# A change to a kernel

A Trainium2 kernel in raw Bass. Each change is traced through the code before it is run; then its result is given, and at the end why.

## The inputs

From the reference program:

~~~python
D_MODEL = 1024
BATCH = 1
SEQ = 512
DEPTH = 1
N_META = 16
EPS = 1e-6
NEG = -1e30
M_HEADS = 8
M_DQK = 64
M_DV = 128
M_CHUNK = 64
A_HEADS = 8
A_NOPE = 128
A_ROPE = 64
A_DV = 128
Q_LORA = 256
KV_LORA = 128
ROPE_THETA = 10000.0
Q_BLOCK = 128
N_EXPERTS = 32
TOP_K = 4
D_FF = 1024
SWIGLU_ALPHA = 1.702
SWIGLU_LIMIT = 7.0
MOE_BLOCK = 128
IN_SIZES = (M_HEADS * M_DQK, M_HEADS * M_DQK, M_HEADS * M_DV, M_HEADS * M_DV,
            2 * M_HEADS, 2 * M_HEADS, Q_LORA, KV_LORA, A_ROPE, 2 * D_MODEL)
D_IN = sum(IN_SIZES)
IN_OFFSETS = tuple(int(s) for s in np.cumsum(IN_SIZES)[:-1])
kernel_name = 'hybrid_mlstm_mla_moe_encoder'
_drawn_inputs = setup_inputs
def setup_inputs(seed: int = 0) -> dict:
    key = jax.random.key(seed)
    ks = jax.random.split(key, 22)
    f32 = jnp.float32
    def nrm(k, shape, scale):
        return jax.random.normal(k, shape, f32) * scale
    def gain(k, shape):
        return 1.0 + 0.02 * jax.random.normal(k, shape, f32)
    f_bias = jnp.linspace(3.0, 6.0, M_HEADS, dtype=f32)[None, None, :]
    return {
        'x': nrm(ks[0], (BATCH, SEQ, D_MODEL), 1.0),
        'meta_tokens': nrm(ks[1], (N_META, D_MODEL), 1.0),
        'norm_mix': gain(ks[2], (DEPTH, D_MODEL)),
        'w_in': nrm(ks[3], (DEPTH, D_MODEL, D_IN), D_MODEL ** -0.5),
        'm_b_i': nrm(ks[4], (DEPTH, 2, M_HEADS), 0.1),
        'm_b_f': f_bias + nrm(ks[5], (DEPTH, 2, M_HEADS), 0.1),
        'm_norm': gain(ks[6], (DEPTH, M_HEADS, M_DV)),
        'w_m_proj': nrm(ks[7], (DEPTH, M_HEADS * M_DV, D_MODEL), (M_HEADS * M_DV) ** -0.5),
        'a_w_uq': nrm(ks[8], (DEPTH, Q_LORA, A_HEADS, A_NOPE + A_ROPE), Q_LORA ** -0.5),
        'a_w_ukv': nrm(ks[9], (DEPTH, KV_LORA, A_HEADS, A_NOPE + A_DV), KV_LORA ** -0.5),
        'a_norm_q': gain(ks[10], (DEPTH, Q_LORA)),
        'a_norm_kv': gain(ks[11], (DEPTH, KV_LORA)),
        'w_a_proj': nrm(ks[12], (DEPTH, A_HEADS * A_DV, D_MODEL), (A_HEADS * A_DV) ** -0.5),
        'w_out': nrm(ks[13], (DEPTH, D_MODEL, D_MODEL), D_MODEL ** -0.5),
        'norm_ffn': gain(ks[14], (DEPTH, D_MODEL)),
        'w_router': nrm(ks[15], (DEPTH, D_MODEL, N_EXPERTS), D_MODEL ** -0.5),
        'b_router': nrm(ks[16], (DEPTH, N_EXPERTS), 0.01),
        'w1': nrm(ks[17], (DEPTH, N_EXPERTS, D_MODEL, 2 * D_FF), D_MODEL ** -0.5),
        'b1': nrm(ks[18], (DEPTH, N_EXPERTS, 2 * D_FF), 0.01),
        'w2': nrm(ks[19], (DEPTH, N_EXPERTS, D_FF, D_MODEL), D_FF ** -0.5),
        'b2': nrm(ks[20], (DEPTH, N_EXPERTS, D_MODEL), 0.01),
        'norm_final': gain(ks[21], (D_MODEL,)),
    }
def setup_inputs(seed=0):
    import zlib
    import numpy as np
    out = dict(_drawn_inputs(seed))
    spreads = {}
    factors = {'m_b_i': 22.425,
     'a_norm_q': 5.521,
     'a_norm_kv': 4.253,
     'b1': 21.918,
     'b2': 25.136,
     'norm_final': 7.527,
     'm_norm': 6.429,
     'norm_ffn': 2.782,
     'b_router': 3.472}
    for name, (base, spread) in spreads.items():
        noise = np.random.default_rng([zlib.crc32(name.encode()), seed]).standard_normal(out[name].shape)
        drawn = base * np.exp(spread * noise) if base else spread * noise
        out[name] = __import__('jax').numpy.asarray(drawn.astype(out[name].dtype))
    for name, factor in factors.items():
        out[name] = (out[name] * factor).astype(out[name].dtype)
    return out
~~~

## The kernel

This version passes the check below. Parts that the changes do not touch are left out, as marked.

~~~python
import numpy as np
from contextlib import ExitStack
import concourse.bass as bass
from concourse import mybir
F32 = mybir.dt.float32
BF16 = mybir.dt.bfloat16
I32 = mybir.dt.int32
ALU = mybir.AluOpType
ACT = mybir.ActivationFunctionType
AX = mybir.AxisListType
P = 128
D = 1024
KT = D // P
T = 512
META = 16
MT = T // P
TK = T + META
H = 8
PAIRS = H // 2
DQK, DV = 64, 128
NOPE, ROPE, ADV = 128, 64, 128
QL, KVL = 256, 128
E = 32
TOPK = 4
FF = 1024
BANK = 512
SLOT = 2048
SLOTS = 12
NEG = -1e30
EPS = 1e-6
C_Q, C_K, C_V, C_O = 0, 512, 1024, 2048
C_IF, C_CQ, C_CKV, C_KR, C_G = 3072, 3104, 3360, 3488, 3552
C_MISC = C_G - C_IF
CAP = 96
TT = CAP // 32
QR = D // 4
NQ = 18
MAXOVER = T * TOPK // (CAP + 1)
OVW = 24
SPARE = CAP
ROUND = 12582912.0
AT_H, AT_END = MT + 1, 2 * MT + 1
ACT_ML, DVE_ML, DVE_AT, DVE_MX = 24, 41, 21, 2
K_ID, K_ONE, K_MF, K_MB, K_US, K_IO, K_EPS, K_HALF, K_QTR, K_END = 0, 128, 256, 384, 512, 640, 672, 673, 674, 676
def constant_tables():
# ... lines 46 to 61 left out
    rope = np.stack([np.tile(cos, (4, 1)), np.concatenate([-sin, sin, -sin, sin])], 1)
# ... lines 63 to 69 left out
    def __init__(self, eng, sem, start=0, per=None):
        self.eng, self.sem, self.start, self.per, self.n = eng, sem, start, per, 0
    def did(self, ins):
        ins.then_inc(self.sem, 1)
        self.n += 1
    def settle(self):
        self.eng.wait_ge(self.sem, self.start + self.n)
    def alone(self, ins):
        self.did(ins)
        self.settle()
    def end(self):
        assert self.per is None or self.per == self.n, (self.per, self.n)
        return self.n
def program(nc, x, meta, norm_mix, w_in, m_b_i, m_b_f, m_norm, w_m_proj, w_uq, w_ukv, a_norm_q,
            a_norm_kv, w_a_proj, w_out, norm_ffn, w_router, b_router, w1, b1, w2, b2, norm_final,
            c_table, c_rope, c_pair, c_spare, out):
    with ExitStack() as ctx:
        build(ctx, nc, x, meta, norm_mix, w_in, m_b_i, m_b_f, m_norm, w_m_proj, w_uq, w_ukv,
              a_norm_q, a_norm_kv, w_a_proj, w_out, norm_ffn, w_router, b_router, w1, b1, w2, b2,
              norm_final, c_table, c_rope, c_pair, c_spare, out)
def build(ctx, nc, x, meta, norm_mix, w_in, m_b_i, m_b_f, m_norm, w_m_proj, w_uq, w_ukv, a_norm_q,
          a_norm_kv, w_a_proj, w_out, norm_ffn, w_router, b_router, w1, b1, w2, b2, norm_final,
          c_table, c_rope, c_pair, c_spare, out):
    def sb(name, cols, dt=F32, rows=P):
        return ctx.enter_context(nc.sbuf_tensor(name, [rows, cols], dt))
    def sem(name):
        return ctx.enter_context(nc.semaphore(name))
    def dram(name, shape, dt):
        return nc.dram_tensor(name, shape, dt, kind="Internal").ap()
    def view(t, at, *dims):
        n = 1
        for d in dims:
            n *= d
        v = t[:, at:at + n]
        if len(dims) == 2:
            v = v.rearrange("p (a b) -> p a b", a=dims[0])
        elif len(dims) == 3:
            v = v.rearrange("p (a b c) -> p a b c", a=dims[0], b=dims[1])
        return v
    ct = sb("ct", K_END)
    ident, ones = ct[:, K_ID:K_ID + P], ct[:, K_ONE:K_ONE + P]
    mask_f, mask_b = ct[:, K_MF:K_MF + P], ct[:, K_MB:K_MB + P]
    before = ct[:, K_US:K_US + P]
# ... lines 113 to 118 left out
    uT = view(uT_sb, 0, KT, TK)
    hm_sb = sb("hm_sb", H * T)
    hmT = view(hm_sb, 0, H, T)
# ... lines 122 to 131 left out
    def col(*dims):
        n = 1
        for d in dims:
            n *= d
        at_small[0] += n
        assert at_small[0] <= 1800, at_small
        return view(small, at_small[0] - n, *dims)
    g_mix = col(KT)
    g_q, g_kv = col(2), col(1)
    g_m = col(H)
# ... lines 142 to 147 left out
    g_pair = col(2)
# ... lines 149 to 152 left out
    PS = ctx.enter_context(nc.psum_tensor("PS", [P, 8, BANK], F32))
    m_dram = dram("m_dram", [64, T], F32)
    dve_steps, act_steps, pool_steps = sem("dve_steps"), sem("act_steps"), sem("pool_steps")
# ... lines 156 to 168 left out
    pe_q, pe_k, pe_v, pe_s, pe_o, pe_pv, pe_t = map(sem, ("pe_q", "pe_k", "pe_v", "pe_s", "pe_o", "pe_pv", "pe_t"))
    diag_ready, decay_ready, q_ready, k_ready, v_ready, s_used, oexp_ready, o_used = map(
        sem, ("diag_ready", "decay_ready", "q_ready", "k_ready", "v_ready", "s_used", "oexp_ready", "o_used"))
    pv_used, hss_ready, hrs_ready, h_ready, t_used = map(sem, ("pv_used", "hss_ready", "hrs_ready", "h_ready", "t_used"))
# ... lines 173 to 213 left out
    def slot(n):
        return n * SLOT
# ... lines 216 to 229 left out
    wv_s, wo_s = view(ring, slot(1), KT, 2 * DV), view(ring, slot(2), KT, 2 * DV)
    DEC = 9 * T
    def dec_f(hh, j):
        return view(ring, slot(3) + hh * DEC + j * T, T)
    def dec_b(hh, j):
        return view(ring, slot(3) + hh * DEC + (5 + j) * T, T)
    def diagonal(hh, d):
        at = slot(3) + hh * DEC + d * 5 * T
        return view(ring, at, MT, T + P)[:, :, 0:P]
    m_bc = view(ring, slot(8), 2, 2, T)
    v_sb = view(ring, slot(9), MT + 1, 2, DV + 1)
    qT, kT = view(ring, slot(10), T), view(ring, slot(10) + T, TK)
    o_sb = view(ring, slot(11), 2, T)
    h_sb = view(ring, slot(11) + 2 * T, 2, MT, DV)
# ... lines 244 to 286 left out
    CHUNK_SLOT = [0, 1, 2, 3, 8, 9, 10, 11, 4, 5, 6, 7]
# ... lines 288 to 291 left out
    def bank(b):
        return PS[:, b, :]
    def group(pe, out, pairs):
        for n, (w, r) in enumerate(pairs):
            last = nc.tensor.matmul(out, w, r, start=n == 0, stop=n == len(pairs) - 1)
        return last
    def passed(eng):
        eng.sem_inc(waits_passed, 1)
    def overflow(eng):
        eng.wait_ge(table_ready, 1)
        return eng.value_load(over_i[0:1, 2 * OVW:2 * OVW + 1], min_val=0, max_val=MAXOVER)
    block = ctx.enter_context(nc.Block())
    @block.sync
    def _(sp):
# ... lines 306 to 312 left out
        def load_ml(i, again):
            if again:
                sp.wait_ge(pe_k, i)
            sp.dma_start(wq_s, win[:, :, bass.ds(i * P + C_Q, P)]).then_inc(ml_w[0], 16)
            sp.dma_start(wk_s, win[:, :, bass.ds(i * P + C_K, P)]).then_inc(ml_w[0], 16)
            if again:
                sp.wait_ge(pe_v, i)
            sp.dma_start(wv_s, win[:, :, bass.ds(i * (2 * DV) + C_V, 2 * DV)]).then_inc(ml_w[1], 16)
            if again:
                sp.wait_ge(pe_o, i * 2)
            sp.dma_start(wo_s, win[:, :, bass.ds(i * (2 * DV) + C_O, 2 * DV)]).then_inc(ml_w[2], 16)
        load_ml(0, False)
        with sp.Fori(1, PAIRS) as i:
            load_ml(i, True)
        sp.wait_ge(pe_k, PAIRS)
        def load_at(i, again):
            if again:
                sp.wait_ge(pe_av2, i)
            for k in range(2):
                for c, w0, w in ((0, 0, NOPE), (2 * NOPE, NOPE, ROPE)):
                    sp.dma_start(w_q[:, k, c:c + 2 * w].rearrange("p (h n) -> p h n", h=2),
                                 wuq[:, k, bass.ds(i * 2, 2), w0:w0 + w]).then_inc(at_w, 16)
            sp.dma_start(w_kv, wukv[:, bass.ds(i * (2 * (NOPE + ADV)), 2 * (NOPE + ADV))]).then_inc(at_w, 16)
        load_at(0, False)
        with sp.Fori(1, PAIRS) as i:
            load_at(i, True)
        sp.wait_ge(t_used, H + 1)
        sp.dma_start(w_g[0], win[:, :, C_G:C_G + P]).then_inc(gx_w[0], 16)
        sp.dma_start(w_g[1], wmp[:, :, 0:P]).then_inc(gx_w[1], 16)
# ... lines 342 to 348 left out
        def load_w1(k, e):
            sp.dma_start(w1_c[k].rearrange("p c n -> p (c n)"),
                         w1v[:, bass.ds(e, 1), k, :].rearrange("p e n -> p (e n)")).then_inc(chunk_in[k], 16)
        def load_w2(c, e):
            sp.dma_start(w2_c[c], w2v[:, bass.ds(e, 1), 2 * c:2 * c + 2, :].rearrange("p e k n -> p (e k) n")).then_inc(chunk_in[8 + c], 16)
        def load_b1(n, e):
            for j in range(4):
                sp.dma_start(b1_bc[n][32 * j:32 * j + 32], b1_cols[bass.ds(e, 1), :, j, :].rearrange("e c n -> (e c) n").partition_broadcast(32)).then_inc(b1_in[n], 16)
        def load_up(i, n, e):
            for k in range(KT):
                if k < KT - 1:
                    sp.wait_ge(w1_used, i * (KT - 1) + (k + 2 - KT))
                else:
                    sp.wait_ge(pe_hid, i)
                load_w1(k, e)
                if k == 0:
                    load_b1(n, e)
        def load_down(i, e):
            for c in range(4):
                if c < 3:
                    sp.wait_ge(w2_used, i * 3 + (c - 2))
                else:
                    sp.wait_ge(pe_y, i)
                load_w2(c, e)
# ... lines 373 to 385 left out
        with sp.If(over > 0):
            with sp.Fori(0, over) as n:
# ... lines 388 to 390 left out
                for j in range(4):
                    sp.dma_start(tab_ov[32 * j:32 * j + 32], tab_by[:, bass.ds(first, TT), bass.ds(expert, 1), :].rearrange("p q e v -> p q (e v)")).then_inc(tabo_in, 16)
                load_up(n + E, 0, expert)
                load_down(n + E, expert)
# ... lines 395 to 403 left out
    def _(pool):
        st = Steps(pool, pool_steps)
        with nc.allow_non_contiguous_dma(reason="small vectors turned to columns"):
            pool.dma_start(g_mix, norm_mix.rearrange("(k p) -> p k", p=P)).then_inc(small_in, 16)
            pool.dma_start(g_q, a_norm_q.rearrange("(k p) -> p k", p=P)).then_inc(small_in, 16)
            pool.dma_start(g_kv, a_norm_kv.rearrange("(k p) -> p k", p=P)).then_inc(small_in, 16)
            pool.dma_start(g_m, m_norm.rearrange("h p -> p h")).then_inc(small_in, 16)
            st.alone(nc.gpsimd.memset(gate_bias, 0.0))
            for d in range(2):
# ... lines 413 to 436 left out
        pool.wait_ge(m_stored, 16)
        nc.gpsimd.memset(v_sb[:, :, :, DV:DV + 1], 1.0).then_inc(ones_ready, 1)
        with pool.Fori(0, PAIRS) as i:
            st = Steps(pool, pool_steps, i * 2 + base, 2)
# ... lines 441 to 444 left out
            for hh in range(2):
# ... lines 446 to 448 left out
                nc.gpsimd.tensor_tensor(hrs[:, hh, :], hrs[:, hh, :], half_bc, ALU.pow).then_inc(hrs_ready, 1)
            pool.wait_ge(decay_ready, i * 2 + 2)
            st.end()
        base += 2 * PAIRS
# ... lines 453 to 463 left out
        st = Steps(pool, pool_steps, base_p)
# ... lines 465 to 491 left out
        def gather(n, idx):
            for t in range(TT):
                pool.indirect_dma_start(out=xg[n][:, t, :], out_offset=None, in_=xt_dram,
                                        in_offset=bass.IndirectOffsetOnAxis(ap=idx[:, t:t + 1], axis=0)).then_inc(xg_in[n], 16)
        def add_rows(n, idx):
            for t in range(TT):
                pool.indirect_dma_start(out=acc_dram, out_offset=bass.IndirectOffsetOnAxis(ap=idx[:, t:t + 1], axis=0),
                                        in_=y_sb[n][:, t, :], in_offset=None, compute_op=ALU.add).then_inc(y_out[n], 16)
        def gather_expert(n, e, at, again=True):
            if again:
                pool.wait_ge(pe_tx, e * 2 - 2)
                passed(pool)
            nc.gpsimd.tensor_copy(idx_g[n].unsqueeze(2), idx4[:, :, bass.ds(e, 1)]).then_inc(idx_ready, 1)
            pool.wait_ge(idx_ready, at)
            passed(pool)
            gather(n, idx_g[n])
        def add_expert(n, e, at, again=True):
            pool.wait_ge(y_ready, e + 2)
            if again:
                pool.wait_ge(y_out[1 - n], (e + n) * 24)
            passed(pool)
            nc.gpsimd.tensor_copy(idx_s[n].unsqueeze(2), idx4[:, :, bass.ds(e, 1)]).then_inc(idx_ready, 1)
            pool.wait_ge(idx_ready, at)
            passed(pool)
            add_rows(n, idx_s[n])
# ... lines 517 to 544 left out
    def _(act):
        st = Steps(act, act_steps)
        for m in range(MT + 1):
            r = P if m < MT else META
            src = xs[:, m, :] if m < MT else meta_sb[0:META, :]
            act.wait_ge(x_tile_in[m], 16)
            act.wait_ge(sumsq_x, m)
            nc.scalar.activation(junk[0:r, 0:D], src, ACT.Square, accum_out=ss[0:r, m:m + 1]).then_inc(sumsq_x, 1)
        act.wait_ge(sumsq_x, MT + 1)
        act.wait_ge(minus_abs, 1)
        st.alone(nc.scalar.activation(g_tmp[64:128, :], g_tmp[64:128, :], ACT.Exp))
        nc.scalar.activation(g_tmp[64:128, :], g_tmp[64:128, :], ACT.Ln, bias=ct[64:128, K_ONE:K_ONE + 1]).then_inc(soft_ready, 1)
        act.wait_ge(m_ready, 1)
        nc.scalar.activation(g_tmp[0:64, :], g_tmp[0:64, :], ACT.Exp, scale=-1.0).then_inc(em_rows, 1)
        act.wait_ge(pe_cq, 1)
        for n in range(2):
            nc.scalar.activation(junk[:, n * T:(n + 1) * T], bank(6 + n), ACT.Square).then_inc(sq_ready, 1)
        act.wait_ge(pe_ckv, 1)
        nc.scalar.activation(junk[:, 2 * T:3 * T], bank(0), ACT.Square).then_inc(sq_ready, 1)
        act.wait_ge(if_used, 1)
        nc.scalar.activation(junk[:, 3 * T:3 * T + META], PS[:, 5, 16:32], ACT.Square).then_inc(sq_ready, 1)
        act.wait_ge(pe_sum, 1)
        nc.scalar.activation(root[:, 0:T], bank(3), ACT.Sqrt, scale=1.0 / QL, bias=eps_col).then_inc(root_ready, 1)
        act.wait_ge(pe_sum, 2)
        nc.scalar.activation(root[:, T:2 * T], bank(4), ACT.Sqrt, scale=1.0 / KVL, bias=eps_col).then_inc(root_ready, 1)
        act.wait_ge(pe_sum, 3)
        nc.scalar.activation(root[:, 2 * T:2 * T + META], PS[:, 3, 0:META], ACT.Sqrt, scale=1.0 / KVL, bias=eps_col).then_inc(root_ready, 1)
        act.wait_ge(gates_ready, 1)
        act.dma_start(m_dram[:, :], nm_nat[0:64, META:TK]).then_inc(m_stored, 16)
        base = st.end()
        with act.Fori(0, PAIRS) as i:
            st = Steps(act, act_steps, i * ACT_ML + base, ACT_ML)
            act.wait_ge(ml_m, i * 64 + 64)
            for hh in range(2):
                act.wait_ge(diag_ready, i * 16 + (8 * hh + 8))
                for j in range(MT - 1):
                    st.did(nc.scalar.activation(dec_f(hh, j)[:, (j + 1) * P:T], m_bc[:, hh, 0, (j + 1) * P:T], ACT.Exp, bias=a_pair[:, j, 0, hh:hh + 1]))
                for j in range(1, MT):
                    st.did(nc.scalar.activation(dec_b(hh, j)[:, 0:j * P], m_bc[:, hh, 1, 0:j * P], ACT.Exp, bias=a_pair[:, j, 1, hh:hh + 1]))
                st.did(nc.scalar.activation(dec_f(hh, MT)[0:META, :], m_bc[0:META, hh, 0, :], ACT.Exp, bias=a_pair[0:META, MT, 0, hh:hh + 1]))
                st.did(nc.scalar.activation(diagonal(hh, 0), diagonal(hh, 0), ACT.Exp))
                nc.scalar.activation(diagonal(hh, 1), diagonal(hh, 1), ACT.Exp).then_inc(decay_ready, 1)
                if hh == 0:
                    act.wait_ge(pe_q, i + 1)
                    nc.scalar.mul(qT, bank(0), DQK ** -0.5).then_inc(q_ready, 1)
            for hh in range(2):
                act.wait_ge(pe_o, i * 2 + (hh + 1))
                nc.scalar.activation(o_sb[:, hh, :], bank((7, 0)[hh]), ACT.Exp, scale=-1.0).then_inc(oexp_ready, 1)
                act.wait_ge(pv_used, i * 2 + (hh + 1))
                for m in range(MT):
                    st.alone(nc.scalar.activation(junk2[:, 0:DV], h_sb[:, hh, m, :], ACT.Square, accum_out=hss[:, hh, m:m + 1]))
                act.sem_inc(hss_ready, 1)
            act.wait_ge(t_used, i * 2 + 3)
            st.end()
        base += ACT_ML * PAIRS
        with act.Fori(0, PAIRS) as i:
            act.wait_ge(pe_aq, i * 2 + 1)
            for hh in range(2):
                nc.scalar.copy(qn[:, hh, :], bank(hh)).then_inc(aq_ready, 1)
            act.wait_ge(pe_ak, i + 1)
            for hh in range(2):
                nc.scalar.copy(kn[:, hh, 0:T], bank(4 + hh)).then_inc(ak_ready, 1)
            for n in range(2 * MT + 2):
                if n < 2 * MT:
                    act.wait_ge(max_ready, i * 8 + (n + 1))
                    if n >= 3:
                        act.wait_ge(pe_pt, i * 8 + (n - 2))
                    s2 = PS[:, 2 * (n % 2):2 * (n % 2) + 2, :].rearrange("p a b -> p (a b)")[:, 0:TK]
                    nc.scalar.activation(pr[:, n % 3, :], s2, ACT.Exp, bias=neg_max[:, n:n + 1], scale=(NOPE + ROPE) ** -0.5,
                                         accum_out=row_sum[:, n:n + 1]).then_inc(exp_ready, 1)
                if n > 1:
# ... lines 616 to 621 left out
        def gates(j, more):
            for n in range(4):
                act.wait_ge(pe_g, j * 4 + (n + 1))
                if n % 2 == 0:
                    act.wait_ge(mix_ready, j + 1)
                    nc.scalar.activation(sg[:, n // 2, :], bank(n), ACT.Sigmoid).then_inc(sig_ready, 1)
                if more:
                    src = (win, wmp, win, wap)[n]
                    at = (C_G, 0, C_G + D, 0)[n]
                    act.dma_start(w_g[n], src[:, :, bass.ds(j * P + (at + P), P)]).then_inc(gx_w[n], 16)
        with act.Fori(0, KT - 1) as j:
            gates(j, True)
        gates(KT - 1, False)
        st = Steps(act, act_steps, base)
# ... lines 636 to 644 left out
        act.wait_ge(ex_in, 1)
        nc.scalar.activation(ex, ex, ACT.Exp).then_inc(ex_ready, 1)
        act.wait_ge(pe_gT, 1)
        nc.scalar.copy(gT[0:E, :], PS[0:E, 2, :]).then_inc(gT_ready, 1)
        def turned_x(e, n):
            for h in range(2):
                act.wait_ge(pe_tx, e * 2 + (h + 1))
                nc.scalar.copy(xgT[n].rearrange("p (j h) (t c) -> p h t j c", h=2, t=TT)[:, h],
                               bank(3 + h)[:, 0:TT * P].rearrange("p (t j c) -> p t j c", t=TT, j=4)).then_inc(xgT_ready, 1)
        def turned_act(e):
            for h in range(2):
                act.wait_ge(pe_ta, e * 2 + (h + 1))
                nc.scalar.copy(actT.rearrange("p (j h) (t c) -> p h t j c", h=2, t=TT)[:, h],
                               bank(6 + h)[:, 0:TT * P].rearrange("p (t j c) -> p t j c", t=TT, j=4)).then_inc(actT_ready, 1)
        def sigmoid(e):
            act.wait_ge(g_ready, e + 1)
            nc.scalar.activation(s_sb, g_sb, ACT.Sigmoid, scale=1.702).then_inc(s_ready, 1)
        def y_rows(e, n, stored):
            act.wait_ge(pe_y, e + 1)
            if stored is not None:
                act.wait_ge(y_out[n], stored)
            nc.scalar.copy(y_sb[n], PS[:, 3:3 + TT, 0:QR]).then_inc(y_ready, 1)
# ... lines 667 to 673 left out
        for e in range(2):
# ... lines 675 to 677 left out
            y_rows(e, e, None)
        with act.Fori(1, E // 2 - 1) as i:
            for n in range(2):
                turned_act(i * 2 + n)
# ... lines 682 to 689 left out
        over = overflow(act)
        with act.If(over > 0):
            with act.Fori(0, over) as n:
                turned_x(n + E, 0)
                sigmoid(n + E)
# ... lines 695 to 697 left out
            act.wait_ge(x_tile_in[m], 32)
            act.wait_ge(sumsq_x, AT_END + m)
            nc.scalar.activation(sq_junk, xs[:, m, :], ACT.Square, accum_out=ss[:, m:m + 1]).then_inc(sumsq_x, 1)
    @block.vector
    def _(dve):
        st = Steps(dve, dve_steps)
        def scale(i, hh):
            dve.wait_ge(hrs_ready, i * 2 + (hh + 1))
            r = hrs[:, hh, :].unsqueeze(2).broadcast_to([P, MT, DV])
            nc.vector.tensor_tensor(h_sb[:, hh], h_sb[:, hh], r, ALU.mult).then_inc(h_ready, 1)
        def gated(i, hh):
            dve.wait_ge(pe_t, i * 2 + (hh + 1))
            nc.vector.scalar_tensor_tensor(hmT[:, bass.ds(i * 2 + hh, 1), :], bank(1 + hh).unsqueeze(1), g_pair[:, hh:hh + 1],
                                           o_sb[:, hh:hh + 1, :], ALU.mult, ALU.mult).then_inc(t_used, 1)
        def turned(m, g):
            c, w = (m * P, P) if m < MT else (T, META)
            src = bank(2 * (m % 2) + g)[:, 0:4 * w].rearrange("p (a b) -> p a b", a=4)
            gain = g_mix[:, 4 * g:4 * g + 4].unsqueeze(2).broadcast_to([P, 4, w])
            dve.wait_ge(pe_ut, 2 * m + g + 1)
            nc.vector.tensor_tensor(uT[:, 4 * g:4 * g + 4, c:c + w], src, gain, ALU.mult).then_inc(ut_ready, 1)
        for m in range(MT + 1):
            r = P if m < MT else META
            src = xs[:, m, :] if m < MT else meta_sb[0:META, :]
            dve.wait_ge(rstd_ready, m + 1)
            dve.wait_ge(x_tile_in[m], 16)
# ... lines 723 to 777 left out
        dve.sem_inc(low_used, 1)
        dve.wait_ge(pe_gt, 1)
        st.did(nc.vector.tensor_copy(a_col[:, 0:MT, :], bank(6)[:, 0:MT * 64].rearrange("p (a b) -> p a b", a=MT)))
        st.did(nc.vector.tensor_copy(a_col[0:META, MT, :], PS[0:META, 6, MT * 64:(MT + 1) * 64]))
        st.did(nc.vector.tensor_copy(em_col, bank(7)[:, 0:MT * 64].rearrange("p (a b) -> p a b", a=MT)))
        st.settle()
        dve.sem_inc(misc_done, 1)
        base = st.end()
        for s in (t_used, ao_ready, mix_ready):
            dve.sem_inc(s, 1)
        a_by = a_col.rearrange("p m (d g) -> p m d g", d=2)
        em_by = em_col.rearrange("p m (d g) -> p m d g", d=2)
        with dve.Fori(0, PAIRS) as i:
            st = Steps(dve, dve_steps, i * DVE_ML + base, DVE_ML)
            st.did(nc.vector.tensor_copy(a_pair[:, 0:MT], a_by[:, 0:MT, :, bass.ds(i * 2, 2)]))
            st.did(nc.vector.tensor_copy(a_pair[0:META, MT], a_by[0:META, MT, :, bass.ds(i * 2, 2)]))
            st.did(nc.vector.tensor_copy(em_pair, em_by[:, :, :, bass.ds(i * 2, 2)]))
            st.did(nc.vector.tensor_copy(g_pair, g_m[:, bass.ds(i * 2, 2)]))
            st.settle()
            dve.wait_ge(ml_m, i * 64 + 64)
            for hh in range(2):
                for d, msk in enumerate((mask_f, mask_b)):
                    for j in range(MT):
                        dst = (dec_f, dec_b)[d](hh, j)[:, j * P:(j + 1) * P]
                        nc.vector.scalar_tensor_tensor(dst, m_bc[:, hh, d, j * P:(j + 1) * P], a_pair[:, j, d, hh:hh + 1], msk,
                                                       ALU.add, ALU.min).then_inc(diag_ready, 1)
            dve.wait_ge(pe_k, i + 1)
            st.did(nc.vector.tensor_copy(kT[:, 0:T], bank(1)))
            nc.vector.tensor_copy(kT[:, T:TK], PS[:, 2, 0:META]).then_inc(k_ready, 1)
            dve.wait_ge(pe_v, i + 1)
            for n in range(2):
                st.did(nc.vector.tensor_copy(v_sb[:, 2 * n:2 * n + 2, :, 0:DV], bank(3 + n).rearrange("p (a b c) -> p a b c", a=2, b=2)))
            nc.vector.tensor_copy(v_sb[0:META, MT, :, 0:DV], PS[0:META, 2, 256:512].rearrange("p (b c) -> p b c", b=2)).then_inc(v_ready, 1)
            for hh in range(2):
                dve.wait_ge(decay_ready, i * 2 + (hh + 1))
                for j in range(MT + 1):
                    n = hh * (MT + 1) + j
                    dve.wait_ge(pe_s, i * 10 + (n + 1))
                    s = bank(5 + n % 2)
                    if j < MT:
                        f, b = dec_f(hh, j)[:, j * P:T], dec_b(hh, j)[:, 0:(j + 1) * P]
                        st.did(nc.vector.tensor_tensor(f, s[:, j * P:T], f, ALU.mult))
                        nc.vector.tensor_tensor(b, s[:, 0:(j + 1) * P], b, ALU.mult).then_inc(s_used, 1)
                    else:
                        f = dec_f(hh, j)[0:META, :]
                        nc.vector.tensor_tensor(f, s[0:META, :], f, ALU.mult).then_inc(s_used, 1)
            def output_gate(hh):
                dve.wait_ge(oexp_ready, i * 2 + (hh + 1))
                st.alone(nc.vector.tensor_scalar(o_sb[:, hh, :], o_sb[:, hh, :], 1.0, None, ALU.add))
                nc.vector.reciprocal(o_sb[:, hh, :], o_sb[:, hh, :]).then_inc(o_used, 1)
            output_gate(0)
            for hh in range(2):
                dve.wait_ge(pe_pv, i * 2 + (hh + 1))
                pv = PS[:, MT * hh:MT * (hh + 1), 0:2 * (DV + 1)].rearrange("p m (d c) -> p m d c", d=2)
                st.did(nc.vector.tensor_copy(rden[:, hh], pv[:, :, :, DV]))
                st.settle()
                st.alone(nc.vector.scalar_tensor_tensor(den[:, hh], rden[:, hh], -1.0, rden[:, hh], ALU.mult, ALU.max))
                st.alone(nc.vector.tensor_tensor(den[:, hh], den[:, hh], em_pair[:, :, :, hh], ALU.max))
                st.alone(nc.vector.reciprocal(rden[:, hh], den[:, hh]))
                for m in range(MT):
                    st.did(nc.vector.tensor_scalar(h_sb[:, hh, m, :], pv[:, m, 0, 0:DV], rden[:, hh, m, 0:1], None, ALU.mult))
                st.settle()
                for m in range(MT):
                    st.did(nc.vector.scalar_tensor_tensor(h_sb[:, hh, m, :], pv[:, m, 1, 0:DV], rden[:, hh, m, 1:2], h_sb[:, hh, m, :], ALU.mult, ALU.add))
                st.settle()
                dve.sem_inc(pv_used, 1)
                scale(i, hh)
            output_gate(1)
            dve.wait_ge(o_used, i * 2 + 2)
            for hh in range(2):
                gated(i, hh)
            dve.wait_ge(t_used, i * 2 + 3)
            st.end()
        base += DVE_ML * PAIRS
        dve.wait_ge(spare_zeroed, 32)
        with dve.Fori(0, PAIRS) as i:
            st = Steps(dve, dve_steps, i * DVE_AT + base, DVE_AT)
            dve.wait_ge(pe_aq, i * 2 + 2)
            st.did(nc.vector.tensor_tensor(r_tmp[:, 0, :], bank(2), cos[:, 0:T], ALU.mult))
            st.did(nc.vector.tensor_tensor(r_tmp[:, 1, :], bank(3), sin[:, 0:T], ALU.mult))
            st.settle()
            nc.vector.tensor_tensor(qr, r_tmp[:, 0, :], r_tmp[:, 1, :], ALU.add).then_inc(ar_ready, 1)
            dve.wait_ge(pe_av, i + 1)
            st.did(nc.vector.tensor_copy(kn[:, :, T:TK], PS[:, 6, 0:2 * META].rearrange("p (a b) -> p a b", a=2)))
            st.did(nc.vector.tensor_copy(va[:, 0:2, :], bank(7).rearrange("p (a b) -> p a b", a=2)))
            st.did(nc.vector.tensor_copy(va[0:META, MT, :], PS[0:META, 6, 256:512]))
            dve.wait_ge(pe_av2, i + 1)
            nc.vector.tensor_copy(va[:, 2:4, :], bank(0).rearrange("p (a b) -> p a b", a=2)).then_inc(av_ready, 1)
            for n in range(2 * MT + 4):
# ... lines 867 to 879 left out
                if n in (MT + 3, 2 * MT + 3):
                        hh = (n - MT - 3) // MT
                        dve.wait_ge(pe_ao, i * 2 + (hh + 1))
                        nc.vector.tensor_copy(attT[:, bass.ds(i * 2 + hh, 1), :], bank(7).unsqueeze(1)).then_inc(ao_ready, 1)
            dve.wait_ge(ao_ready, i * 2 + 3)
            st.end()
        base += DVE_AT * PAIRS
        with dve.Fori(0, KT) as j:
# ... lines 888 to 893 left out
            st.alone(nc.vector.tensor_tensor(sg[:, 1, :], bank(3), sg[:, 1, :], ALU.mult))
            nc.vector.tensor_tensor(mixT[:, bass.ds(j, 1), :], mix_tmp.unsqueeze(1), sg[:, 1:2, :], ALU.add).then_inc(mix_ready, 1)
            st.end()
        base += DVE_MX * KT
        st = Steps(dve, dve_steps, base)
# ... lines 899 to 909 left out
        def over_m(v):
            return v.unsqueeze(2).broadcast_to([P, MT, E])
        def over_t(v):
            return v.unsqueeze(1).broadcast_to([P, MT, E])
        V = nc.vector
# ... lines 915 to 1010 left out
    def _(pe):
        pe.wait_ge(const_in, 16)
        for m in range(MT + 1):
            r = P if m < MT else META
            pe.wait_ge(un_ready, m + 1)
            for g in range(2):
# ... lines 1017 to 1020 left out
                last.then_inc(pe_ut, 1)
        def with_u(out, w, c0=0, c1=T):
            return group(pe, out, [(w[:, k], uT[:, k, c0:c1]) for k in range(KT)])
        pe.wait_ge(ut_ready, 2 * (MT + 1))
        pe.wait_ge(pad_ready, 1)
        c0 = C_CKV - C_IF
        with_u(PS[:, 5, 0:16], w_if, T, TK)
        with_u(PS[:, 5, 16:32], w_misc[:, :, c0:c0 + P], T, TK)
        for n in range(2):
            with_u(PS[:, 5, 32 + 16 * n:48 + 16 * n], w_kr[:, n], T, TK)
        with_u(bank(4), w_if).then_inc(pe_if, 1)
        c0 = C_CQ - C_IF
        for n in range(2):
            last = with_u(bank(6 + n), w_misc[:, :, c0 + n * P:c0 + (n + 1) * P])
        last.then_inc(pe_cq, 1)
        c0 = C_CKV - C_IF
        with_u(bank(0), w_misc[:, :, c0:c0 + P]).then_inc(pe_ckv, 1)
        pe.wait_ge(sq_ready, 2)
        group(pe, bank(3), [(ones, junk[:, n * T:(n + 1) * T]) for n in range(2)]).then_inc(pe_sum, 1)
        with_u(bank(1), w_kr[:, 0])
        pe.wait_ge(sq_ready, 4)
        pe.wait_ge(if_used, 1)
        group(pe, bank(4), [(ones, junk[:, 2 * T:3 * T])]).then_inc(pe_sum, 1)
        pe.wait_ge(root_ready, 1)
        group(pe, PS[:, 3, 0:META], [(ones, junk[:, 3 * T:3 * T + META])]).then_inc(pe_sum, 1)
        with_u(bank(2), w_kr[:, 1]).then_inc(pe_kr, 1)
        pe.wait_ge(gates_ready, 1)
        pe.wait_ge(low_used, 1)
        for m in range(MT):
            nc.tensor.transpose(PS[:, 6, m * 64:(m + 1) * 64], a_nat[0:64, META + m * P:META + (m + 1) * P], ident[0:64, 0:64])
            nc.tensor.transpose(PS[:, 7, m * 64:(m + 1) * 64], em_nat[0:64, META + m * P:META + (m + 1) * P], ident[0:64, 0:64])
        nc.tensor.transpose(PS[0:META, 6, MT * 64:(MT + 1) * 64], a_nat[0:64, 0:META], ident[0:64, 0:64]).then_inc(pe_gt, 1)
        pe.wait_ge(misc_done, 1)
        pe.wait_ge(ones_ready, 1)
        with pe.Fori(0, PAIRS) as i:
            pe.wait_ge(ml_w[0], i * 32 + 32)
            with_u(bank(0), wq_s).then_inc(pe_q, 1)
            pe.wait_ge(t_used, i * 2 + 1)
            with_u(bank(1), wk_s)
            with_u(PS[:, 2, 0:META], wk_s, T, TK).then_inc(pe_k, 1)
            pe.wait_ge(ml_w[1], i * 16 + 16)
            for m in range(MT):
                group(pe, PS[:, 3 + m // 2, (m % 2) * 256:(m % 2 + 1) * 256], [(uT[:, k, m * P:(m + 1) * P], wv_s[:, k, :]) for k in range(KT)])
            pe.wait_ge(k_ready, i + 1)
            group(pe, PS[0:META, 2, 256:512], [(uT[:, k, T:TK], wv_s[:, k, :]) for k in range(KT)]).then_inc(pe_v, 1)
            pe.wait_ge(q_ready, i + 1)
            for hh in range(2):
                for j in range(MT + 1):
                    n = hh * (MT + 1) + j
                    if n >= 2:
                        pe.wait_ge(s_used, i * 10 + (n - 1))
                    r = P if j < MT else META
                    h0 = DQK * hh
                    if j == MT:
                        passed(pe)
                    nc.tensor.matmul(PS[0:r, 5 + n % 2, :], kT[h0:h0 + DQK, j * P:j * P + r], qT[h0:h0 + DQK, :], start=True, stop=True).then_inc(pe_s, 1)
            pe.wait_ge(ml_w[2], i * 16 + 16)
            with_u(bank(7), wo_s[:, :, 0:DV]).then_inc(pe_o, 1)
            pe.wait_ge(v_ready, i + 1)
            for hh in range(2):
                if hh == 1:
                    pe.wait_ge(oexp_ready, i * 2 + 1)
                pe.wait_ge(s_used, i * 10 + 5 * (hh + 1))
                for m in range(MT):
                    c = slice(m * P, (m + 1) * P)
                    fwd = [(dec_f(hh, j)[:, c], v_sb[:, j, hh, :]) for j in range(m + 1)] + [(dec_f(hh, MT)[0:META, c], v_sb[0:META, MT, hh, :])]
                    bwd = [(dec_b(hh, j)[:, c], v_sb[:, j, hh, :]) for j in range(m, MT)]
                    group(pe, PS[:, MT * hh + m, 0:DV + 1], fwd)
                    last = group(pe, PS[:, MT * hh + m, DV + 1:2 * (DV + 1)], bwd)
                last.then_inc(pe_pv, 1)
            pe.wait_ge(pv_used, i * 2 + 1)
            with_u(bank(0), wo_s[:, :, DV:2 * DV]).then_inc(pe_o, 1)
            for hh in range(2):
                if hh == 1:
                    pe.wait_ge(oexp_ready, i * 2 + 2)
                pe.wait_ge(h_ready, i * 2 + (hh + 1))
                for m in range(MT):
                    last = nc.tensor.transpose(PS[:, 1 + hh, m * P:(m + 1) * P], h_sb[:, hh, m, :], ident)
                last.then_inc(pe_t, 1)
        pe.wait_ge(t_used, H + 1)
        with pe.Fori(0, PAIRS) as i:
            pe.wait_ge(swap_ready, i * 4 + 4)
            pe.wait_ge(ao_ready, i * 2 + 1)
            for hh in range(2):
                last = group(pe, bank(hh), [(w_q[:, k, hh * NOPE:(hh + 1) * NOPE], cqT[:, k, :]) for k in range(2)])
            last.then_inc(pe_aq, 1)
            group(pe, bank(2), [(w_q[:, k, 2 * NOPE:2 * (NOPE + ROPE)], cqT[:, k, :]) for k in range(2)])
            group(pe, bank(3), [(w_swap[:, k], cqT[:, k, :]) for k in range(2)]).then_inc(pe_aq, 1)
            for hh in range(2):
                wk = w_kv[:, hh * (NOPE + ADV):hh * (NOPE + ADV) + NOPE]
                group(pe, bank(4 + hh), [(wk, ckvT[:, 0:T])])
                last = group(pe, PS[:, 6, hh * META:(hh + 1) * META], [(wk, ckvT[:, T:TK])])
            last.then_inc(pe_ak, 1)
            wv = w_kv.rearrange("p (h c) -> p h c", h=2)[:, :, NOPE:NOPE + ADV]
            for m in range(2):
                group(pe, PS[:, 7, m * 256:(m + 1) * 256], [(ckvT[:, m * P:(m + 1) * P], wv)])
            group(pe, PS[0:META, 6, 256:512], [(ckvT[:, T:TK], wv)]).then_inc(pe_av, 1)
            pe.wait_ge(aq_ready, i * 2 + 2)
            for m in range(2, 4):
                last = group(pe, PS[:, 0, (m - 2) * 256:(m - 1) * 256], [(ckvT[:, m * P:(m + 1) * P], wv)])
            last.then_inc(pe_av2, 1)
            pe.wait_ge(ar_ready, i + 1)
            pe.wait_ge(ak_ready, i * 2 + 2)
            pe.wait_ge(av_ready, i + 1)
            for n in range(2 * MT + 3):
                if n < 2 * MT:
                    hh, m = n // MT, n % MT
                    if n >= 2:
                        pe.wait_ge(exp_ready, i * 8 + (n - 1))
                    h0 = ROPE * hh
                    for b, c, w in ((2 * (n % 2), 0, T), (2 * (n % 2) + 1, T, META)):
                        last = group(pe, PS[:, b, 0:w], [(qn[:, hh, m * P:(m + 1) * P], kn[:, hh, c:c + w]),
                                                         (qr[h0:h0 + ROPE, m * P:(m + 1) * P], krT[h0:h0 + ROPE, c:c + w])])
                    last.then_inc(pe_sc, 1)
                if n in (MT + 2, 2 * MT + 2):
# ... lines 1136 to 1141 left out
                    vs.append((va[0:META, MT, hh * ADV:(hh + 1) * ADV], prT[0:META, MT, :]))
                    group(pe, bank(7), vs).then_inc(pe_ao, 1)
                if 1 < n < 2 * MT + 2:
                    k, hh, m = n - 2, (n - 2) // MT, (n - 2) % MT
# ... lines 1146 to 1150 left out
                    for j in range(MT):
                        nc.tensor.transpose(PS[:, 4 + k % 2, j * P:(j + 1) * P], pr[:, k % 3, j * P:(j + 1) * P], ident)
                    nc.tensor.transpose(PS[0:META, 6, m * P:(m + 1) * P], pr[:, k % 3, T:TK], ident).then_inc(pe_pt, 1)
        pe.wait_ge(ao_ready, H + 1)
        with pe.Fori(0, KT) as j:
            for n in range(4):
# ... lines 1157 to 1161 left out
                src = (uT[:, :, 0:T], hmT, uT[:, :, 0:T], attT)[n]
                group(pe, bank(n), [(w_g[n][:, k], src[:, k, :]) for k in range(KT)]).then_inc(pe_g, 1)
        pe.wait_ge(mix_ready, KT + 1)
        pe.wait_ge(wo_in, 16)
        for m in range(MT):
            for c in range(2):
                group(pe, bank(2 * m + c), [(mixT[:, k, m * P:(m + 1) * P], w_o[:, k, c * BANK:(c + 1) * BANK]) for k in range(KT)]).then_inc(pe_h, 1)
        for m in range(MT):
            pe.wait_ge(xt_ready, m + 1)
# ... lines 1171 to 1182 left out
        for m in range(MT):
            group(pe, PS[:, 1, m * E:(m + 1) * E], [(ones, sel[:, n, :]) for n in range(m)] + [(before, sel[:, m, :])])
        group(pe, PS[:, 1, MT * E:(MT + 1) * E], [(ones, sel[:, n, :]) for n in range(MT)]).then_inc(pe_pos, 1)
        pe.wait_ge(g_all_ready, 1)
        for m in range(MT):
# ... lines 1188 to 1190 left out
        def turn_x(e, n, gathers):
            pe.wait_ge(xg_in[n], gathers)
            for h in range(2):
                for t in range(TT):
                    last = nc.tensor.transpose(PS[:, 3 + h, t * P:(t + 1) * P], xg[n][:, t, h * P:(h + 1) * P], ident)
                last.then_inc(pe_tx, 1)
        def turn_act(e):
            pe.wait_ge(act_ready, e * TT + TT)
            for h in range(2):
                for t in range(TT):
                    last = nc.tensor.transpose(PS[:, 6 + h, t * P:(t + 1) * P], act_sb[:, t, h * P:(h + 1) * P], ident)
                last.then_inc(pe_ta, 1)
        def up_start(e):
            pe.wait_ge(xgT_ready, e * 2 + 2)
            passed(pe)
        def up(e, n, k):
            pe.wait_ge(chunk_in[k], e * 16 + 16)
            for t in range(TT):
                for j in range(4):
                    last = nc.tensor.matmul(PS[32 * j:32 * j + 32, t, :].rearrange("p (c n) -> p c n", c=2), xgT[n][:, k, 32 * t:32 * t + 32],
                                            w1_c[k][:, :, j * QR:(j + 1) * QR], start=k == 0, stop=k == KT - 1)
            last.then_inc(pe_hid if k == KT - 1 else w1_used, 1)
        def down(e):
            pe.wait_ge(actT_ready, e * 2 + 2)
            pe.wait_ge(y_ready, e + 1)
            for k in range(KT):
                if k % 2 == 0:
                    pe.wait_ge(chunk_in[8 + k // 2], e * 16 + 16)
                for t in range(TT):
                    for j in range(4):
                        last = nc.tensor.matmul(PS[32 * j:32 * j + 32, 3 + t, 0:QR], actT[:, k, 32 * t:32 * t + 32],
                                                w2_c[k // 2][:, k % 2, j * QR:(j + 1) * QR], start=k == 0, stop=k == KT - 1)
                if k % 2 == 1:
                    last.then_inc(pe_y if k == KT - 1 else w2_used, 1)
        TURN = 4
        def step(e, n, gathers):
# ... lines 1227 to 1270 left out
_CORE = ["norm_mix", "w_in", "m_b_i", "m_b_f", "m_norm", "w_m_proj", "a_w_uq", "a_w_ukv", "a_norm_q",
         "a_norm_kv", "w_a_proj", "w_out", "norm_ffn", "w_router", "b_router", "w1", "b1", "w2", "b2"]
def kernel(**inputs):
# ... lines 1274 to 1281 left out
    args = [nc.dram_tensor(f"in_{n}", a.shape, mybir.dt.from_np(a.dtype), kind="ExternalInput").ap() for n, a in arrays.items()]
    out = nc.dram_tensor("out_dram", (T, D), F32, kind="ExternalOutput").ap()
# ... lines 1284 to 1287 left out
~~~

## The check

Each version is built for the chip and then run in the instruction-level simulator with its race detector on. The run must end, and the outputs must be finite and agree with the reference within bounds. A version can fail by a data race, a semaphore race, a deadlock, NaN or inf, wrong values, a read of memory that it has not written, or a refusal by the build. The simulator fills memory that was never written with NaN and refuses most reads of bytes that still belong to an earlier tile.

## Change 1, to the kernel above

~~~diff
--- before.py
+++ after.py
@@ -572,7 +572,7 @@
         act.wait_ge(gates_ready, 1)
         act.dma_start(m_dram[:, :], nm_nat[0:64, META:TK]).then_inc(m_stored, 16)
         base = st.end()
-        with act.Fori(0, PAIRS) as i:
+        def ml_pair(i, before):
             st = Steps(act, act_steps, i * ACT_ML + base, ACT_ML)
             act.wait_ge(ml_m, i * 64 + 64)
             for hh in range(2):
@@ -587,15 +587,20 @@
                 if hh == 0:
                     act.wait_ge(pe_q, i + 1)
                     nc.scalar.mul(qT, bank(0), DQK ** -0.5).then_inc(q_ready, 1)
+            if before:
+                act.wait_ge(t_used, i * 2 + 1)
             for hh in range(2):
                 act.wait_ge(pe_o, i * 2 + (hh + 1))
-                nc.scalar.activation(o_sb[:, hh, :], bank((7, 0)[hh]), ACT.Exp, scale=-1.0).then_inc(oexp_ready, 1)
+                nc.scalar.activation(o_sb[:, hh, :], bank(7 - hh), ACT.Exp, scale=-1.0).then_inc(oexp_ready, 1)
+            for hh in range(2):
                 act.wait_ge(pv_used, i * 2 + (hh + 1))
                 for m in range(MT):
                     st.alone(nc.scalar.activation(junk2[:, 0:DV], h_sb[:, hh, m, :], ACT.Square, accum_out=hss[:, hh, m:m + 1]))
                 act.sem_inc(hss_ready, 1)
-            act.wait_ge(t_used, i * 2 + 3)
             st.end()
+        ml_pair(0, False)
+        with act.Fori(1, PAIRS) as i:
+            ml_pair(i, True)
         base += ACT_ML * PAIRS
         with act.Fori(0, PAIRS) as i:
             act.wait_ge(pe_aq, i * 2 + 1)
@@ -707,7 +712,7 @@
             nc.vector.tensor_tensor(h_sb[:, hh], h_sb[:, hh], r, ALU.mult).then_inc(h_ready, 1)
         def gated(i, hh):
             dve.wait_ge(pe_t, i * 2 + (hh + 1))
-            nc.vector.scalar_tensor_tensor(hmT[:, bass.ds(i * 2 + hh, 1), :], bank(1 + hh).unsqueeze(1), g_pair[:, hh:hh + 1],
+            nc.vector.scalar_tensor_tensor(hmT[:, bass.ds(i * 2 + hh, 1), :], bank(5 + hh).unsqueeze(1), g_pair[:, hh:hh + 1],
                                            o_sb[:, hh:hh + 1, :], ALU.mult, ALU.mult).then_inc(t_used, 1)
         def turned(m, g):
             c, w = (m * P, P) if m < MT else (T, META)
@@ -787,12 +792,11 @@
             dve.sem_inc(s, 1)
         a_by = a_col.rearrange("p m (d g) -> p m d g", d=2)
         em_by = em_col.rearrange("p m (d g) -> p m d g", d=2)
-        with dve.Fori(0, PAIRS) as i:
+        def ml_pair(i, before):
             st = Steps(dve, dve_steps, i * DVE_ML + base, DVE_ML)
             st.did(nc.vector.tensor_copy(a_pair[:, 0:MT], a_by[:, 0:MT, :, bass.ds(i * 2, 2)]))
             st.did(nc.vector.tensor_copy(a_pair[0:META, MT], a_by[0:META, MT, :, bass.ds(i * 2, 2)]))
             st.did(nc.vector.tensor_copy(em_pair, em_by[:, :, :, bass.ds(i * 2, 2)]))
-            st.did(nc.vector.tensor_copy(g_pair, g_m[:, bass.ds(i * 2, 2)]))
             st.settle()
             dve.wait_ge(ml_m, i * 64 + 64)
             for hh in range(2):
@@ -804,16 +808,20 @@
             dve.wait_ge(pe_k, i + 1)
             st.did(nc.vector.tensor_copy(kT[:, 0:T], bank(1)))
             nc.vector.tensor_copy(kT[:, T:TK], PS[:, 2, 0:META]).then_inc(k_ready, 1)
+            if before:
+                for hh in range(2):
+                    gated(i - 1, hh)
+                dve.wait_ge(t_used, i * 2 + 1)
+            st.did(nc.vector.tensor_copy(g_pair, g_m[:, bass.ds(i * 2, 2)]))
             dve.wait_ge(pe_v, i + 1)
             for n in range(2):
                 st.did(nc.vector.tensor_copy(v_sb[:, 2 * n:2 * n + 2, :, 0:DV], bank(3 + n).rearrange("p (a b c) -> p a b c", a=2, b=2)))
             nc.vector.tensor_copy(v_sb[0:META, MT, :, 0:DV], PS[0:META, 2, 256:512].rearrange("p (b c) -> p b c", b=2)).then_inc(v_ready, 1)
-            for hh in range(2):
-                dve.wait_ge(decay_ready, i * 2 + (hh + 1))
-                for j in range(MT + 1):
-                    n = hh * (MT + 1) + j
-                    dve.wait_ge(pe_s, i * 10 + (n + 1))
-                    s = bank(5 + n % 2)
+            dve.wait_ge(decay_ready, i * 2 + 2)
+            for j in range(MT + 1):
+                for hh in range(2):
+                    dve.wait_ge(pe_s, i * 10 + (2 * j + hh + 1))
+                    s = bank(2 * (j % 3) + hh)
                     if j < MT:
                         f, b = dec_f(hh, j)[:, j * P:T], dec_b(hh, j)[:, 0:(j + 1) * P]
                         st.did(nc.vector.tensor_tensor(f, s[:, j * P:T], f, ALU.mult))
@@ -825,7 +833,8 @@
                 dve.wait_ge(oexp_ready, i * 2 + (hh + 1))
                 st.alone(nc.vector.tensor_scalar(o_sb[:, hh, :], o_sb[:, hh, :], 1.0, None, ALU.add))
                 nc.vector.reciprocal(o_sb[:, hh, :], o_sb[:, hh, :]).then_inc(o_used, 1)
-            output_gate(0)
+            for hh in range(2):
+                output_gate(hh)
             for hh in range(2):
                 dve.wait_ge(pe_pv, i * 2 + (hh + 1))
                 pv = PS[:, MT * hh:MT * (hh + 1), 0:2 * (DV + 1)].rearrange("p m (d c) -> p m d c", d=2)
@@ -842,12 +851,14 @@
                 st.settle()
                 dve.sem_inc(pv_used, 1)
                 scale(i, hh)
-            output_gate(1)
             dve.wait_ge(o_used, i * 2 + 2)
-            for hh in range(2):
-                gated(i, hh)
-            dve.wait_ge(t_used, i * 2 + 3)
             st.end()
+        ml_pair(0, False)
+        with dve.Fori(1, PAIRS) as i:
+            ml_pair(i, True)
+        for hh in range(2):
+            gated(PAIRS - 1, hh)
+        dve.wait_ge(t_used, H + 1)
         base += DVE_ML * PAIRS
         dve.wait_ge(spare_zeroed, 32)
         with dve.Fori(0, PAIRS) as i:
@@ -1052,35 +1063,52 @@
         nc.tensor.transpose(PS[0:META, 6, MT * 64:(MT + 1) * 64], a_nat[0:64, 0:META], ident[0:64, 0:64]).then_inc(pe_gt, 1)
         pe.wait_ge(misc_done, 1)
         pe.wait_ge(ones_ready, 1)
-        with pe.Fori(0, PAIRS) as i:
+        def turn_h(i):
+            pe.wait_ge(pv_used, i * 2 + 2)
+            for hh in range(2):
+                pe.wait_ge(h_ready, i * 2 + (hh + 1))
+                for m in range(MT):
+                    last = nc.tensor.transpose(PS[:, 5 + hh, m * P:(m + 1) * P], h_sb[:, hh, m, :], ident)
+                last.then_inc(pe_t, 1)
+        def scores(i, j):
+            r = P if j < MT else META
+            if j == MT:
+                passed(pe)
+            for hh in range(2):
+                h0 = DQK * hh
+                nc.tensor.matmul(PS[0:r, 2 * (j % 3) + hh, :], kT[h0:h0 + DQK, j * P:j * P + r], qT[h0:h0 + DQK, :], start=True, stop=True).then_inc(pe_s, 1)
+        def ml_pair(i, before):
             pe.wait_ge(ml_w[0], i * 32 + 32)
+            if before:
+                pe.wait_ge(pv_used, i * 2 - 1)
             with_u(bank(0), wq_s).then_inc(pe_q, 1)
-            pe.wait_ge(t_used, i * 2 + 1)
             with_u(bank(1), wk_s)
             with_u(PS[:, 2, 0:META], wk_s, T, TK).then_inc(pe_k, 1)
+            if before:
+                turn_h(i - 1)
             pe.wait_ge(ml_w[1], i * 16 + 16)
             for m in range(MT):
                 group(pe, PS[:, 3 + m // 2, (m % 2) * 256:(m % 2 + 1) * 256], [(uT[:, k, m * P:(m + 1) * P], wv_s[:, k, :]) for k in range(KT)])
             pe.wait_ge(k_ready, i + 1)
             group(pe, PS[0:META, 2, 256:512], [(uT[:, k, T:TK], wv_s[:, k, :]) for k in range(KT)]).then_inc(pe_v, 1)
             pe.wait_ge(q_ready, i + 1)
-            for hh in range(2):
-                for j in range(MT + 1):
-                    n = hh * (MT + 1) + j
-                    if n >= 2:
-                        pe.wait_ge(s_used, i * 10 + (n - 1))
-                    r = P if j < MT else META
-                    h0 = DQK * hh
-                    if j == MT:
-                        passed(pe)
-                    nc.tensor.matmul(PS[0:r, 5 + n % 2, :], kT[h0:h0 + DQK, j * P:j * P + r], qT[h0:h0 + DQK, :], start=True, stop=True).then_inc(pe_s, 1)
+            scores(i, 0)
             pe.wait_ge(ml_w[2], i * 16 + 16)
             with_u(bank(7), wo_s[:, :, 0:DV]).then_inc(pe_o, 1)
             pe.wait_ge(v_ready, i + 1)
+            scores(i, 1)
+            if before:
+                pe.wait_ge(t_used, i * 2 + 1)
+            scores(i, 2)
+            pe.wait_ge(s_used, i * 10 + 2)
+            scores(i, 3)
+            group(pe, bank(6), [(wo_s[:, k, DV:2 * DV], uT[:, k, 0:T]) for k in range(KT)]).then_inc(pe_o, 1)
+            pe.wait_ge(s_used, i * 10 + 4)
+            scores(i, 4)
+            pe.wait_ge(s_used, i * 10 + 10)
             for hh in range(2):
                 if hh == 1:
-                    pe.wait_ge(oexp_ready, i * 2 + 1)
-                pe.wait_ge(s_used, i * 10 + 5 * (hh + 1))
+                    pe.wait_ge(oexp_ready, i * 2 + 2)
                 for m in range(MT):
                     c = slice(m * P, (m + 1) * P)
                     fwd = [(dec_f(hh, j)[:, c], v_sb[:, j, hh, :]) for j in range(m + 1)] + [(dec_f(hh, MT)[0:META, c], v_sb[0:META, MT, hh, :])]
@@ -1088,15 +1116,10 @@
                     group(pe, PS[:, MT * hh + m, 0:DV + 1], fwd)
                     last = group(pe, PS[:, MT * hh + m, DV + 1:2 * (DV + 1)], bwd)
                 last.then_inc(pe_pv, 1)
-            pe.wait_ge(pv_used, i * 2 + 1)
-            with_u(bank(0), wo_s[:, :, DV:2 * DV]).then_inc(pe_o, 1)
-            for hh in range(2):
-                if hh == 1:
-                    pe.wait_ge(oexp_ready, i * 2 + 2)
-                pe.wait_ge(h_ready, i * 2 + (hh + 1))
-                for m in range(MT):
-                    last = nc.tensor.transpose(PS[:, 1 + hh, m * P:(m + 1) * P], h_sb[:, hh, m, :], ident)
-                last.then_inc(pe_t, 1)
+        ml_pair(0, False)
+        with pe.Fori(1, PAIRS) as i:
+            ml_pair(i, True)
+        turn_h(PAIRS - 1)
         pe.wait_ge(t_used, H + 1)
         with pe.Fori(0, PAIRS) as i:
             pe.wait_ge(swap_ready, i * 4 + 4)
~~~

### Trace

1. Hunks in order.
 - ACT: the pair loop becomes `ml_pair`, pair 0 peeled. A `t_used` wait precedes the `o_sb` exps, which read banks 7 and 6. The closing `t_used` wait goes.
 - DVE `gated`: reads banks 5+hh.
 - DVE pair body: the `g_pair` copy moves after the previous pair's `gated`. Score products run j-major over banks 2*(j%3)+hh, and both `output_gate` calls precede PV. The last `gated` calls follow the loop.
 - PE: `turn_h` (banks 5, 6) is delayed into the next pair. Scores use banks 0-5, and the second output projection uses bank 6.

2. ACT, o_sb. Could pair i's exp overwrite `o_sb` while `gated(i-1)` still reads it? `t_used` starts at 1 (`dve.sem_inc(s, 1)`) and gains 2 per pair. At i=1 the wait is for 3, met only when both `gated(0)` instructions have finished. At i=3 it is 7, which is three pairs. The new `act.wait_ge(t_used, i * 2 + 1)` protects it. Pair 0 has no earlier reader.

3. ACT banks. `bank(7 - hh)` gives 7, then 6. PE increments `pe_o` after `with_u(bank(7), ...)` and then after `group(pe, bank(6), ...)`, so values 2i+1 and 2i+2 match. ACT steps: 2*(3+3+1+1)+8 = 24 = `ACT_ML`.

4. ACT, squares and the removed tail wait. Squares read `h_sb` after `pv_used`. The in-place `scale` waits on `hrs_ready`, which Pool raises (lines 446-448 are left out, unchanged). PE transposes only after `h_ready`. After the loop ACT waits on `pe_aq`, which PE reaches only past `pe.wait_ge(t_used, H + 1)`, so the `qn` copy cannot run before the last `gated`.

5. DVE start of pair i. `a_pair` is overwritten while ACT might still use it? In pair i-1 DVE passed `decay_ready` 2(i-1)+2, raised by ACT's last decay exp; ACT is strict FIFO. `em_pair` was last read by a settled DVE step. Diagonal blocks of `dec_f`/`dec_b` were last read by PE's PV, and DVE waited for `pe_pv` 2(i-1)+2. ACT's off-diagonal writes follow `diag_ready`, hence follow that same wait.

6. DVE `gated` and `g_pair`. For i=1: `gated(0, hh)` waits `pe_t` 1 and 2, reads banks 5 and 6, `g_pair` of pair 0 and `o_sb`; then `t_used` 3; then `g_pair` is replaced. The replacement is visible next trip, since later `st.alone` calls settle the total including it. For `o_sb`, the reciprocals are covered by `dve.wait_ge(o_used, i * 2 + 2)`. After the loop, `gated(3)` waits `pe_t` 7 and 8, and `t_used` reaches 9 = H+1.

7. DVE count. 3 copies + g_pair 1 + kT 1 + v 2 + products 4*2 = 8 + gates 2 + PV 2*(1+3+4+4) = 24 gives 41 = `DVE_ML`. The closure reads `base` before `base += DVE_ML * PAIRS`, so start values are right. The parameter `before` shadows the outer table only inside `ml_pair`; the later use in `(before, sel[:, m, :])` is outside it.

8. PE, head of pair i.
 - The q projection writes bank 0, last holding PV of hh=0. `pv_used` 2i-1 (i=1: 1; i=3: 5) means that half was read and settled; it covers banks 0-3, so k into banks 1 and 2 is safe too.
 - In pair 0 the dropped `t_used` 1 wait matters only if something was read between `misc_done` and that increment. DVE issues just sequencer increments there, and PE waits `misc_done`.
 - `turn_h(i-1)` writes banks 5 and 6 after `pv_used` 2i, so PV hh=1 in banks 4-7 is read. ACT's read of 6 and 7 was passed at `oexp_ready` before PV hh=1.
 - v writes banks 3 and 4, both free; the meta part in bank 2 waits `k_ready`.

9. PE scores, by bank.
 - j=0: banks 0, 1. Bank 0's ACT reader is closed by `q_ready`; bank 1's DVE reader precedes the `k_ready` instruction on the same FIFO.
 - Bank 7: the output projection, released in step 8.
 - j=1: banks 2, 3 after `v_ready`.
 - j=2: banks 4, 5. v left bank 4; bank 5 has `gated(i-1)` as reader, closed by `t_used` 2i+1.
 - j=3: banks 0, 1 after `s_used` 10i+2, both j=0 products.
 - Bank 6: `gated(i-1)` was its last reader, same `t_used` wait; in pair 0 `misc_done` covers it.
 - j=4: banks 2, 3 after `s_used` 10i+4.
 PV waits `s_used` 10i+10 and, before banks 4-7, `oexp_ready` 2i+2. DVE waits `pe_s` 10i+2j+hh+1, which matches the issue order, and names the same banks.

10. Row tiles. Heads use `kT` rows 0-63 and 64-127, hence different row tiles, which the Trainium skill's PSUM page forbids in one bank at once. The adjacent pair writes banks 2*(j%3) and 2*(j%3)+1, never the same. Reuse by other groups has a reader's semaphore between, except bank 6 and 7, which hold full-array work.

11. Other buffers. `qT` is rewritten after `pe_q` i+1, issued after pair i-1's scores; matmuls complete in program order. `kT` and `v_sb` are rewritten after DVE saw all ten `pe_s` and both `pe_pv`. `h_sb` is rewritten by DVE after `gated(i-1)` waited on `pe_t`. `wo_s` reload waits `pe_o` 2i, after both projections. SP's `pe_k` PAIRS wait now comes without a preceding `t_used` wait on PE; what `w_q` occupies is left out, but the old wait covered only earlier pairs' `gated`, and the position of `pe_k` relative to wq/wk reads is unchanged.

12. Is there a cycle? For pair 1: PE issues q and k, needing `ml_w[0]` 64, which SP loads after `pe_k` 1, and `pv_used` 1. It then needs `h_ready` 2, from DVE pair 0, through Pool and ACT of pair 0. None of those waits on pair 1. DVE then has `pe_k` 2, raises `k_ready`, and waits `pe_t`, issued by PE before v. `t_used` 3 releases ACT, whose decays and q copy came earlier. PE raises `pe_o` 3 before its `t_used` wait, and `pe_o` 4 after `s_used` 12, which needs only decays. DVE's `output_gate(1)` comes after all products, when PE has already issued the bank 6 group. PV follows. The last trip ends with `turn_h(3)`, outside the loop, feeding the final `gated`. The order has no loop.

13. `passed(pe)` now runs once per pair instead of twice. No printed line waits on `waits_passed`, and one increment still follows the only wait before the j=4 matmuls. Whether a left-out line counts it is not visible. Expressions such as `i * 2 - 1` resemble the existing `e * 2 - 2`; `gated(i - 1, hh)` starts at index 0 for i=1, in range. All operands keep their kinds: one PSUM input per DVE instruction.

14. Weighing. No fault was met. The riskiest new accesses are PE's writes of banks 5 and 6 in pair i after the delayed transposes, closed by `pe.wait_ge(t_used, i * 2 + 1)`, and ACT's `o_sb` write, closed by its own copy of that wait. The residual doubt is left-out code around Pool and `waits_passed`. The forecast is a pass.

Verdict before the run: it passes the check (chance of passing: 88 in 100).

### Result

The version passed the check.

## Why change 1 passed

A near version failed with a data race:

~~~text
PsumBankConflict: PSUM bank conflict (core 0): PE WRITE(PS) and the earlier DVE READ(PS) both use PSUM bank 5, partitions 0-31, and nothing orders them: the earlier instruction is DVE instruction #128 and engine PE is only synchronized with DVE instructions through #118.
[cut]
~~~

From that version to this one:

~~~diff
--- before.py
+++ after.py
@@ -1065,4 +1065,5 @@
         pe.wait_ge(ones_ready, 1)
         def turn_h(i):
+            pe.wait_ge(pv_used, i * 2 + 2)
             for hh in range(2):
                 pe.wait_ge(h_ready, i * 2 + (hh + 1))
~~~

The tightest place is the first transpose group in `turn_h`. It writes `PS[:, 5 + hh, ...]`, so head 0 lands in bank 5. Head 1's PV results occupy banks 4 to 7, because DVE reads `pv = PS[:, MT * hh:MT * (hh + 1), ...]` with `MT` = 4.

DVE handles the heads in order: it finishes head 0, raises `pv_used`, calls `scale(i, 0)`, which raises `h_ready`, and only then reads head 1's banks. `h_ready` at `i * 2 + 1` therefore says nothing about those reads. The line `pe.wait_ge(pv_used, i * 2 + 2)` does: the second `sem_inc` of the pair follows the `st.settle()` after head 1's last PSUM read.

The near version lacks exactly that line. Its message reports a PE write and an earlier DVE read in bank 5, with PE synchronized only through DVE #118 while the reader is #128. The pair is likely the head 0 transpose against a head 1 `pv` read; the message gives no source lines. Head 1's own transposes wait for `h_ready` at `i * 2 + 2`, which already follows those reads.

The rule comes from the message, and the PSUM page agrees: two engines on one bank and quadrant must be ordered. Before the change `gated` read `bank(1 + hh)`, outside head 1's PV banks.

The trace in hindsight. The forecast was right. Step 8 decided it: "`turn_h(i-1)` writes banks 5 and 6 after `pv_used` 2i", and (i-1)*2+2 is 2i. Step 14 nevertheless ranked the later score and projection writes as riskiest.

Step 10 is false in "except bank 6 and 7": `t_used`, `oexp_ready` and `pv_used` separate bank 6's uses, and `oexp_ready` and `pv_used` bank 7's.

Step 12 is false in "which needs only decays": for pair 1, `s_used` 12 also needs `gated(0)` with `t_used` 3, `pe_v` 2 and `pe_s` 11 and 12. All are met, so no cycle follows.

Steps 4, 11 and 13 rested partly on left-out lines (Pool, the place of `w_q`, users of `waits_passed`). The pass settles those doubts for the checker; on a chip they are not run.

To carry over. When a software-pipelining change moves transposes into other PSUM banks, list which head's results still sit in each new bank, and check that the semaphore waited on is raised after that head's reads, not merely after the transposed data is ready.
